# A change to a kernel

A Trainium2 kernel in Tile for eight cores. Each change is traced through the code before it is run; then its result is given, and at the end why.

## The inputs

From the reference program:

~~~python
D_MODEL = 1024
BATCH = 1
SEQ = 256
DEPTH = 2
CTX_LEN = 256
GRID_W = 64
EPS = 1e-6
CONV_W = D_MODEL // 4
CONV_K = 31
MLSTM_DH = 64
MLSTM_W = D_MODEL // 4
MLSTM_HEADS = MLSTM_W // MLSTM_DH
MLSTM_CHUNK = 64
DIFF_DH = 64
DIFF_DV = 2 * DIFF_DH
DIFF_W = D_MODEL // 2
DIFF_HEADS = DIFF_W // DIFF_DV
MIX_W = CONV_W + MLSTM_W + DIFF_W
Q_BLOCK = 128
ROPE_BASE = 10000.0
AXIS_ROT = DIFF_DH // 2
IN_SIZES = (2 * CONV_W, MLSTM_W, MLSTM_W, MLSTM_W, MLSTM_W, 4 * MLSTM_HEADS, 2 * DIFF_HEADS * DIFF_DH, 2 * DIFF_HEADS * DIFF_DH, DIFF_W)
IN_W = sum(IN_SIZES)
PEER_HEADS = 8
PEER_DK = 128
N_KEYS = 128
N_EXPERTS = N_KEYS * N_KEYS
PEER_TOPK = 16
TOKEN_BLOCK = 128
kernel_name = "hybrid_conv_mlstm_diffattn_peer_block"
_drawn_inputs = setup_float32
def setup_float32(seed: int = 0) -> dict:
    key = jax.random.key(0)
    ks = jax.random.split(key, 24)
    f32 = jnp.float32
    def nrm(k, shape, scale):
        return jax.random.normal(k, shape, f32) * scale
    gate_offset = jnp.array([0.0, 3.0, 0.0, 3.0], f32)[None, :, None]
    return {
        "x": nrm(ks[0], (BATCH, SEQ, D_MODEL), 1.0),
        "c": nrm(ks[1], (BATCH, D_MODEL), 1.0),
        "ctx": nrm(ks[2], (BATCH, CTX_LEN, D_MODEL), 1.0),
        "c_ctx": nrm(ks[3], (D_MODEL,), 1.0),
        "ada_w": nrm(ks[4], (DEPTH, D_MODEL, 6 * D_MODEL), 0.5 * D_MODEL ** -0.5),
        "ada_b": nrm(ks[5], (DEPTH, 6 * D_MODEL), 0.02),
        "norm1_g": 1.0 + nrm(ks[6], (DEPTH, D_MODEL), 0.02),
        "norm2_g": 1.0 + nrm(ks[7], (DEPTH, D_MODEL), 0.02),
        "w_in": nrm(ks[8], (DEPTH, D_MODEL, IN_W), D_MODEL ** -0.5),
        "conv_w": nrm(ks[9], (DEPTH, CONV_K, 1, CONV_W), CONV_K ** -0.5),
        "conv_b": nrm(ks[10], (DEPTH, CONV_W), 0.02),
        "conv_ln_g": 1.0 + nrm(ks[11], (DEPTH, CONV_W), 0.02),
        "conv_ln_b": nrm(ks[12], (DEPTH, CONV_W), 0.02),
        "mlstm_gate_b": gate_offset + nrm(ks[13], (DEPTH, 4, MLSTM_HEADS), 0.5),
        "mlstm_norm_g": 1.0 + nrm(ks[14], (DEPTH, MLSTM_DH), 0.02),
        "diff_lambda": nrm(ks[15], (DEPTH, 4, DIFF_DH), 0.1),
        "diff_norm_g": 1.0 + nrm(ks[16], (DEPTH, DIFF_DV), 0.02),
        "w_out": nrm(ks[17], (DEPTH, MIX_W, D_MODEL), MIX_W ** -0.5),
        "peer_wq": nrm(ks[18], (DEPTH, D_MODEL, PEER_HEADS * PEER_DK), D_MODEL ** -0.5),
        "peer_keys": nrm(ks[19], (DEPTH, PEER_HEADS, 2, N_KEYS, PEER_DK // 2), (PEER_DK // 2) ** -0.5),
        "peer_u": nrm(ks[20], (DEPTH, N_EXPERTS, D_MODEL), D_MODEL ** -0.5),
        "peer_v": nrm(ks[21], (DEPTH, N_EXPERTS, D_MODEL), PEER_HEADS ** -0.5),
        "final_g": 1.0 + nrm(ks[22], (D_MODEL,), 0.02),
    }
def setup_float32(seed=0):
    import zlib
    import numpy as np
    out = dict(_drawn_inputs(seed))
    spreads = {}
    factors = {'norm1_g': 5.138,
     'norm2_g': 4.378,
     'conv_b': 7.519,
     'conv_ln_g': 8.0,
     'conv_ln_b': 8.0,
     'mlstm_norm_g': 8.0,
     'diff_lambda': 8.0,
     'diff_norm_g': 7.298,
     'final_g': 2.828}
    for name, (base, spread) in spreads.items():
        noise = np.random.default_rng([zlib.crc32(name.encode()), seed]).standard_normal(out[name].shape)
        drawn = base * np.exp(spread * noise) if base else spread * noise
        out[name] = jnp.asarray(drawn.astype(out[name].dtype))
    for name, factor in factors.items():
        out[name] = (out[name] * factor).astype(out[name].dtype)
    return out
def setup_inputs():
    return {k: jnp.asarray(v).astype(jnp.bfloat16) for k, v in setup_float32(0).items()}
~~~

## The kernel

This version passes the check below. Parts that the changes do not touch are left out, as marked.

~~~python
import math
import numpy as np
import ml_dtypes
from concourse import mybir
import concourse.bass as bass
from concourse.kernels.custom_comms.mesh import (
    tile_mesh_allgather_device,
    tile_mesh_alltoall_device,
)
A = mybir.AluOpType
AF = mybir.ActivationFunctionType
AX = mybir.AxisListType
f32 = mybir.dt.float32
bf = mybir.dt.bfloat16
# ... lines 15 to 83 left out
def bc(ap, shape):
    return ap.to_broadcast(shape)
# ... lines 86 to 88 left out
def _kernel(tc, ins, outs):
    nc = tc.nc
    V, S, T, G = nc.vector, nc.scalar, nc.tensor, nc.gpsimd
# ... lines 92 to 94 left out
    with tc.sbuf_pool(name="cp", bufs=1) as C, tc.sbuf_pool(name="wp", bufs=1) as W, \
# ... lines 96 to 99 left out
        def pu(dt=f32, w=512):
            return PS.tile([128, w], dt, name="pu", tag="pu", bufs=2)
# ... lines 102 to 142 left out
        ident = C.tile([128, 128], bf, name="ident")
        nc.scalar.dma_start(out=ident[:], in_=con["id"][:, :])
# ... lines 145 to 159 left out
        rows = C.tile([98, 128], bf, name="rows")
        G.memset(rows[:], 0.0)
# ... lines 162 to 173 left out
        def addrows(key, ap2d, eng=G):
            n = ap2d.shape[0]
            eng.dma_start(out=rows[pos[0]:pos[0] + n, :], in_=ap2d)
# ... lines 177 to 188 left out
        G.dma_start(out=rows[64:66, 0:32], in_=ins["conv_b"][:, :])
        RO["cb"] = 64
        G.dma_start(out=rows[96:98, 0:64], in_=ins["mlstm_norm_g"][:, :])
# ... lines 192 to 222 left out
        def make_wif(l):
            tg = fh()
            tv = tg[:, 0:256].rearrange("p (k q c) -> p k q c", q=2, c=16)
            for q in range(2):
                G.tensor_tensor(tv[:, :, q], wins[l][:, :, 544:560],
                                bc(fl[:, 6 + 16 * q:22 + 16 * q].unsqueeze(1), [128, 8, 16]), A.mult)
            ws = sm(16)
            V.tensor_reduce(ws[:].rearrange("p (k q) -> p k q", q=2), tv, AX.X, A.add)
            wif = wt([128, 8, 128], bf, "wif", "wif")
            G.tensor_copy(wif[:].rearrange("p k (q c) -> p k q c", q=2),
                          bc(ws[:].rearrange("p (k q) -> p k q", q=2).unsqueeze(3), [128, 8, 2, 64]))
            wifs[l] = wif
# ... lines 235 to 237 left out
        code = pkt[:, 680:734].bitcast(i32)
# ... lines 239 to 308 left out
        def u_fill(l, n, engs="VS"):
            for _ in range(n):
                i = unext[l]
                if i >= 16:
                    return
                if UT[l] is None:
                    UT[l] = wt([128, 8, 2048], bf, "UT", "UT")
                u_load(l, i + 1)
                unext[l] += 1
                pt = pu(bf, 1024)
                for k in range(8):
                    T.transpose(pt[:, 128 * k:128 * k + 128], ust[l, i][:, 128 * k:128 * k + 128], ident[:])
                dst = UT[l][:, :, 128 * i:128 * i + 128]
                src = pt[:].rearrange("p (k j) -> p k j", k=8)
                if engs[i % len(engs)] == "V":
                    V.tensor_copy(dst, src)
                else:
                    S.activation(dst, src, AF.Copy)
                if i not in ublk:
                    u_load(l, uld[l] + 1)
        cp_ = pu(bf, 1024)
        T.transpose(cp_[:, 0:16], crow[:], ident[0:16, 0:16])
# ... lines 331 to 336 left out
        V.reciprocal(sg[:], sg[:])
        V.tensor_tensor(sg[:], sg[:], cT[:], A.mult)
        s4 = C.tile([128, 4, 8], f16, name="s4")
        sgv = sg[:].rearrange("p (v k) -> p v k", v=2)
        V.tensor_copy(s4[:, 0:2, :], sgv)
        V.tensor_tensor(s4[:, 2:4, :], sgv, s4[:, 0:2, :], A.subtract)
        xT = C.tile([128, 2, 8, 32], f32, name="xT")
        xp = pu(bf, 1024)
        for k in range(8):
            T.transpose(xp[:, 64 * k:64 * k + 64], xin[:, 128 * k:128 * k + 128], ident[0:64, 0:64])
        V.tensor_copy(xT[:].rearrange("p h k u -> p k h u"), xp[:, 0:512].rearrange("p (k h u) -> p k h u", k=8, h=2))
        ion = C.tile([128, 128], i32, name="ion")
        G.iota(ion[:], pattern=[[1, 128]], base=0, channel_multiplier=0)
        ix = C.tile([128, 128, 8], f16, name="ix")
        G.tensor_copy(ix[:], bc(ion[:].unsqueeze(2), [128, 128, 8]))
        bd = C.tile([128, 128], bf, name="bd")
        G.memset(bd[:], 0.0)
        G.memset(bd[0:64, 0:64], 1.0)
        G.memset(bd[64:128, 64:128], 1.0)
        UB = C.tile([128, 2, 284], f16, name="UB")
        G.memset(UB[:], 0.0)
        w1 = C.tile([64, 512], f32, name="w1")
        G.memset(w1[32:64, :], 1.0)
        w2 = C.tile([64, 512], f32, name="w2")
        G.memset(w2[0:32, :], 1.0 / 32)
        vS = C.tile([128, 4, 65], f16, name="vS")
        G.memset(vS[:], 1.0)
        id16 = C.tile([128, 128], f16, name="id16")
        G.tensor_copy(id16[:], ident[:])
        vec = C.tile([128, 98], f32, name="vec")
        def vcol(key, l, n):
            return vec[:, RO[key] + l * n:RO[key] + (l + 1) * n]
        def rsq(out, in_, scale, n):
            t = sm(n)
            S.activation(t[:], in_, AF.Ln, scale=scale, bias=eps[:])
            S.activation(out, t[:], AF.Exp, scale=-0.5)
        def pstat(xv, nh, eng="S"):
            NT = 32 * nh
            sq = fr(bf, 1024)
            sqv = sq[:, 0:8 * NT].rearrange("p (h k u) -> p h k u", k=8, u=32)
            if eng == "S":
                S.activation(sqv, xv, AF.Square)
            else:
                V.tensor_tensor(sqv, xv, xv, A.mult)
            pss = pu()
            for k in range(8):
                T.matmul(pss[:, 0:NT].rearrange("p (h u) -> p h u", h=nh), lhsT=onesb[:], rhs=sqv[:, :, k, :],
                         start=(k == 0), stop=(k == 7))
            rs = sm(64)
            rsq(rs[:, 0:NT], pss[:, 0:NT], 1.0 / 1024, NT)
            return rs[:, 0:NT].rearrange("p (h u) -> p h u", h=nh)
        def rep_k(ap, nh):
            return [bc(ap[:, h, :].unsqueeze(1), [128, 8, 32]) for h in range(nh)]
        modS = {}
        modc = [C.tile([128, 6, 2], f32, name="mod%d" % l) for l in range(2)]
        def mod_mm(l):
            pm = pu()
            for ct in range(6):
                for k in range(8):
                    T.matmul(pm[:, 4 * ct:4 * ct + 4], lhsT=ada[l, k // 4][:, k % 4, 128 * ct:128 * ct + 128],
                             rhs=s4[:, :, k], start=(k == 0), stop=(k == 7))
            mod = modc[l]
            pv = pm[:, 0:24].rearrange("p (c v) -> p c v", v=4)
            V.tensor_tensor(mod[:], pv[:, :, 0:2], bc(abT[:, 6 * l:6 * l + 6].unsqueeze(2), [128, 6, 2]), A.add)
            V.tensor_tensor(mod[:], pv[:, :, 2:4], mod[:], A.add)
            gather([mod[:].rearrange("p c v -> p (c v)")])
        def warm(n):
            b = pu()
            for _ in range(n):
                T.matmul(b[:].rearrange("p (a b) -> p a b", b=8), lhsT=id16[:], rhs=ix[:, 0:64, :], start=True, stop=True)
        def mchunk(l, m):
            return modT[l][:, 8 * m:8 * m + 8, :].rearrange("p k v -> p v k")
        A1 = [None, None]
        A2 = [None, None]
        def make_A(l, which=(0, 1)):
            for q, (nm, lst, m) in enumerate((("n1", A1, 1), ("n2", A2, 4))):
                if q not in which:
                    continue
                t = C.tile([128, 2, 8], f32, name="A_%s%d" % (nm, l))
                V.scalar_tensor_tensor(t[:], mchunk(l, m), 1.0, bc(vcol(nm, l, 8).unsqueeze(1), [128, 2, 8]),
# ... lines 417 to 423 stand in the diff
            V.tensor_tensor(xnv[:, h], xT[:, h], rep_k(rs0, 2)[h], A.mult)
# ... lines 425 to 431 stand in the diff
        warm(8)
        hTt = {}
# ... lines 434 to 444 stand in the diff
            cw4 = sm(256, bf)
            pc = pu()
            for l in range(2):
                G.tensor_copy(cw4[0:32, 128 * l:128 * l + 128].rearrange("p (g c) -> p g c", g=4),
                              bc(cwr[:, l, :].unsqueeze(1), [32, 4, 32]))
                T.matmul(pc[:, 32 * l:32 * l + 32], lhsT=cw4[0:32, 128 * l:128 * l + 128], rhs=ident[0:32, 0:32],
                         start=True, stop=True)
            wsel = sm(16)
            for g in range(4):
                V.tensor_copy(wsel[32 * g:32 * g + 32, :].rearrange("p (l j) -> p l j", l=2),
                              pc[32 * g:32 * g + 32, 0:64].rearrange("p (l j g) -> p l j g", l=2, g=4)[:, :, :, g])
            for l in range(2):
                CW[l] = wt([128, 8, 128], bf, "CW", "CW%d" % l)
                V.tensor_tensor(CW[l][:], bc(em.unsqueeze(1), [128, 8, 128]),
                                bc(wsel[:, 8 * l:8 * l + 8].unsqueeze(2), [128, 8, 128]), A.mult)
        gsel = C.tile([128, 4, 16], f32, name="gsel")
        ifb = C.tile([128, 4], f32, name="ifb")
        nlam = C.tile([128, 2], f32, name="nlam")
        gd = C.tile([128, 2], f32, name="gd")
        def make_ifb():
            V.tensor_scalar(cbm[:], vec[:, RO["cb"]:RO["cb"] + 2], fl[:, 2:3], None, A.mult)
            for l in range(2):
                for q in range(2):
                    V.tensor_tensor(gsel[:, 2 * l + q, :], gb[:, 16 * l:16 * l + 16],
                                    fl[:, 6 + 16 * q:22 + 16 * q], A.mult)
            V.tensor_reduce(ifb[:], gsel[:], AX.X, A.add)
        def make_small():
            lpr = fh()
            dlv = dl[:].rearrange("p (a b d) -> p a b d", a=4, b=2)
            V.tensor_tensor(lpr[:].rearrange("p (a d) -> p a d", a=4), dlv[:, :, 0, :], dlv[:, :, 1, :], A.mult)
            lsum = sm(4)
            V.tensor_reduce(lsum[:], lpr[:].rearrange("p (a d) -> p a d", a=4), AX.X, A.add)
            lex = sm(4)
            S.activation(lex[:], lsum[:], AF.Exp)
            for l in range(2):
                li = 0.8 - 0.6 * math.exp(-0.3 * l)
                V.tensor_tensor(nlam[:, l:l + 1], lex[:, 2 * l + 1:2 * l + 2], lex[:, 2 * l:2 * l + 1], A.subtract)
                V.tensor_scalar(nlam[:, l:l + 1], nlam[:, l:l + 1], -li, None, A.add)
                V.tensor_scalar(gd[:, l:l + 1], vcol("dng", l, 1), 1.0 - li, None, A.mult)
        KT = [None, None]
        def make_keys(l):
            KT[l] = wt([128, 8, 128], bf, "KT", "KT")
            kp = pu(bf, 1024)
            for h in range(8):
                T.transpose(kp[:, 128 * h:128 * h + 128], keyr[l][:, h, :, :].rearrange("p a d -> p (a d)"), ident[:])
            S.activation(KT[l][:], kp[:].rearrange("p (h n) -> p h n", h=8), AF.Copy)
        def mod_hl(xnv, nh, h0, Am, shc, hi, lo):
            for h in range(nh):
                V.tensor_tensor(xnv[:, h], xnv[:, h], bc(Am[:, h0 + h].unsqueeze(2), [128, 8, 32]), A.mult)
                V.tensor_tensor(xnv[:, h], xnv[:, h], bc(shc[:, h0 + h].unsqueeze(2), [128, 8, 32]), A.add)
                S.activation(hi[:, h], xnv[:, h], AF.Copy)
                V.tensor_tensor(lo[:, h], xnv[:, h], hi[:, h], A.subtract)
        def modnorm(xv, nh, h0, Am, shc, hi, lo):
            xa = fr()
            xav = xa[:, 0:256 * nh].rearrange("p (h k u) -> p h k u", k=8, u=32)
            sq = fr(bf, 1024)
            sqv = sq[:, 0:256 * nh].rearrange("p (h k u) -> p h k u", k=8, u=32)
            S.activation(sqv, xv, AF.Square)
            for h in range(nh):
                V.tensor_tensor(xav[:, h], xv[:, h], bc(Am[:, h0 + h].unsqueeze(2), [128, 8, 32]), A.mult)
            pss = pu()
            NT = 32 * nh
            for k in range(8):
                T.matmul(pss[:, 0:NT].rearrange("p (h u) -> p h u", h=nh), lhsT=onesb[:], rhs=sqv[:, :, k, :],
                         start=(k == 0), stop=(k == 7))
            rs = sm(64)
            rsq(rs[:, 0:NT], pss[:, 0:NT], 1.0 / 1024, NT)
            rv = rs[:, 0:NT].rearrange("p (h u) -> p h u", h=nh)
            for h in range(nh):
                V.tensor_tensor(xav[:, h], xav[:, h], bc(rv[:, h].unsqueeze(1), [128, 8, 32]), A.mult)
                V.tensor_tensor(xav[:, h], xav[:, h], bc(shc[:, h0 + h].unsqueeze(2), [128, 8, 32]), A.add)
                S.activation(hi[:, h], xav[:, h], AF.Copy)
            for h in range(nh):
                V.tensor_tensor(lo[:, h], xav[:, h], hi[:, h], A.subtract)
        hs0 = wt([128, 2, 2, 8, 32], f16, "hs", "GS", 2)
        make_A(0, (0,))
        mod_hl(xnv, 2, 0, A1[0], mchunk(0, 0), hs0[:, 0], hs0[:, 1])
        gather([hs0[:, a, hf].rearrange("p k u -> p (k u)") for hf in range(2) for a in range(2)])
        win_rest(after(hs0[0:1, 1, 1, 7, 31:32]))
        ld(out=dl[:], in_=ins["diff_lambda"][:, :, :].rearrange("l g h -> (l g h)").partition_broadcast(128))
# ... lines 525 to 546 left out
        def snd_begin(s):
            if s.l not in srt:
                srt[s.l] = wt([128, 4, 8, 4, 32], f16, "sr", "GS", 2)
            s.snd, s.rcv = srt[s.l][:, 2 * s.hf], srt[s.l][:, 2 * s.hf + 1]
            begin([s.rcv.rearrange("p r a t -> p r (a t)")])
# ... lines 552 to 560 left out
        def p_qk(s):
            s.pQK = ps()[:, 0:256]
            proj(s, s.pQK, lambda k: s.w[:, k, 0:128], [0, 1], True, True)
# ... lines 564 to 592 left out
        def m_rope(s):
            pSw = pu()
# ... lines 595 to 604 left out
        def m_scan(s):
# ... lines 606 to 612 left out
            on = bc(one1[0:64, :], [64, 256])
            ze = bc(zer1[0:64, :], [64, 256])
# ... lines 615 to 625 left out
        def m_scan2(s):
            c0 = s.c0
            Bn, c_, nf, nb, ze, init, keep = s.scan
            V.tensor_tensor_scan(nf, c_, ze, init(2), A.max, A.max)
            V.tensor_tensor_scan(nb[:, ::-1], c_[:, ::-1], ze, init(3), A.max, A.max)
            keep(2, nf[:, 255:256])
            keep(3, nb[:, 0:1])
            if s.q:
                nfs = fh()
                S.mul(nfs[32:64, :], nf[32:64, :], fl[32:64, 4:5])
                V.scalar_tensor_tensor(w2[32:64, c0:c0 + 256], nb[32:64, :], fl[32:64, 5:6], nfs[32:64, :], A.mult, A.add)
                s.mt = fh()
                V.scalar_tensor_tensor(s.mt[32:64, :], w2[32:64, c0:c0 + 256], -32.0, Bn[32:64, :], A.mult, A.add)
# ... lines 639 to 687 left out
                else:
                    V.tensor_copy(dst, u16[0:32, 0:256])
        def m_emt(s):
            pm4 = pu()
            for i in range(2):
                T.matmul(pm4[:, i:i + 1], lhsT=s.mt[32:33, 128 * i:128 * i + 128], rhs=one1[32:33, :],
                         start=True, stop=True)
            s.emt = sm(4)
            S.activation(s.emt[:, 0:2], pm4[:, 0:2], AF.Exp, scale=-1.0)
        def m_weight(s, j0):
            if j0 == 0:
                s.mP = wt([128, 4 if s.hf else 2, 256], f16, "mP", "mP%d" % s.hf)
            pD, pSm = ps(), ps()
            inseg = s.hf == 0 or j0 == 2
            t = slice(s.c0, s.c0 + 256)
            for z in range(2):
                j = j0 + z
                o = pD[:, 256 * z:256 * z + 256]
                T.matmul(o, lhsT=w1[:, 128 * j:128 * j + 128], rhs=w2[:, t], start=True, stop=not inseg)
                if inseg:
                    T.matmul(o, lhsT=ident[:], rhs=mkt[:, z, :], start=False, stop=True)
                T.matmul(pSm[:, 256 * z:256 * z + 256], lhsT=mkT[:, 128 * j:128 * j + 128], rhs=s.mqT, start=True, stop=True)
            dj = fr()
            S.activation(dj[:], pD[:], AF.Exp)
            V.tensor_tensor(s.mP[:, j0:j0 + 2, :].rearrange("p j t -> p (j t)"), pSm[:], dj[:], A.mult)
        def m_trans(s):
            s.PT = wt([128, 2 * (s.hf + 1), 256], f16, "PT", "PT%d" % s.hf)
            for i in range(2):
                pt = pu(f16, 1024)
                for kt in range(s.nk // 128):
                    T.transpose(pt[:, 128 * kt:128 * kt + 128], s.pr[i][:, 128 * kt:128 * kt + 128], id16[:])
                src = pt[:, 0:s.nk].rearrange("p (k q) -> p k q", q=128)
                dst = s.PT[:, :, 128 * i:128 * i + 128]
                if i % 2 == 0:
                    V.tensor_copy(dst, src)
                else:
                    S.activation(dst, src, AF.Copy)
        def slot(s, j):
            return s.snd[:, :, j, :]
        def pview(ap):
            return ap.rearrange("p (s u) -> p s u", s=8)
        def m_conv(s):
            s.pCO = ps()
            for j in range(8):
                T.matmul(s.pCO[:, 0:256], lhsT=CW[s.l][:, j, :], rhs=UB[:, s.hf, 4 * j:4 * j + 256],
                         start=(j == 0), stop=(j == 7))
            S.activation(slot(s, 1), pview(s.pCO[:, 0:256]), AF.Identity, bias=cbm[:, s.l:s.l + 1])
            pOg = pu()
            T.matmul(pOg[:, 0:256], lhsT=em[64:96, :], rhs=s.oS[64:96, :], start=True, stop=True)
            S.activation(slot(s, 2), pview(pOg[:, 0:256]), AF.Copy)
        def m_out(s):
            pN = ps()
            n = 2 * (s.hf + 1)
            for i in range(2):
                for j in range(n):
                    T.matmul(pN[:, 65 * i:65 * i + 65], lhsT=s.mP[:, j, 128 * i:128 * i + 128], rhs=vS[:, j, :],
                             start=(j == 0), stop=(j == n - 1))
            pO = s.pCO[:, 256:512]
            for kt in range(n):
                T.matmul(pO, lhsT=vd[:, kt, :], rhs=s.PT[:, kt, :], start=(kt == 0), stop=(kt == n - 1))
            pNv = pN[:, 0:130].rearrange("p (i c) -> p i c", c=65)
            den = sm(4)
            S.activation(den[:, 0:2], pNv[:, :, 64], AF.Abs)
            V.tensor_tensor(den[:, 0:2], den[:, 0:2], s.emt[:, 0:2], A.max)
            V.reciprocal(den[:, 0:2], den[:, 0:2])
            h2m = fh(f16, 512)
            h2v = h2m[:, 0:256].rearrange("p (i g e) -> p i g e", g=2, e=64)
            for g in range(2):
                V.tensor_tensor(h2v[:, :, g, :], pNv[:, :, 0:64], bc(den[:, 0:2].unsqueeze(2), [128, 2, 64]), A.mult)
            S.activation(slot(s, 3), pview(pO), AF.Copy)
            s.h2v = h2v
        def m_out2(s):
            h2v = s.h2v
            ph = pu(f16, 1024)
            for i in range(2):
                T.transpose(ph[:, 128 * i:128 * i + 128], h2v[:, i, :, :].rearrange("p g e -> p (g e)"), id16[:])
            V.tensor_scalar(slot(s, 0), pview(ph[:, 0:256]), fl[:, 3:4], None, A.mult)
            a2a(s.snd.rearrange("p s a t -> p s (a t)"))
        NT = 32
        def t_stat(s):
# ... lines 768 to 776 stand in the diff
            rv = s.rcv.rearrange("p (h s) a t -> p h s a t", s=2)
            V.scalar_tensor_tensor(odv, rv[:, :, 1, 3, :], nlam[:, l:l + 1], rv[:, :, 0, 3, :], A.mult, A.add)
            sq = fh(bf, 512)
            s.sq2 = sq2 = fh()
            V.tensor_tensor(sq[:, 2 * NT:6 * NT], od[:, 0:4 * NT], od[:, 0:4 * NT], A.mult)
            S.activation(sq2[:, 0:2 * NT].rearrange("p (q t) -> p q t", q=2), s.yc, AF.Square)
            S.activation(sq[:, 0:2 * NT].rearrange("p (q t) -> p q t", q=2), s.hsm, AF.Square)
            V.tensor_copy(sq2[:, 2 * NT:4 * NT].rearrange("p (q t) -> p q t", q=2), s.yc)
            s.pst = pst = ps()
            T.matmul(pst[:, 2 * NT:6 * NT], lhsT=onesb[:], rhs=sq[:, 2 * NT:6 * NT], start=True, stop=True)
            for q in range(2):
                T.matmul(pst[:, 6 * NT:7 * NT], lhsT=ones[:], rhs=sq2[:, (2 + q) * NT:(3 + q) * NT],
                         start=(q == 0), stop=(q == 1))
            for q in range(2):
                T.matmul(pst[:, 7 * NT:8 * NT], lhsT=ones[:], rhs=sq2[:, q * NT:(q + 1) * NT],
                         start=(q == 0), stop=(q == 1))
            T.matmul(pst[:, 0:2 * NT], lhsT=bd[:], rhs=sq[:, 0:2 * NT], start=True, stop=True)
        def t_mix(s):
            l, pst, od, sq2 = s.l, s.pst, s.od, s.sq2
            rs = fh()
            mu = sm(32)
            mu2 = sm(32)
            s.mix = mix = wt([128, 8, NT], f16, "mix", "mix", 2)
            ez = fh()
            S.activation(ez[:, 2 * NT:4 * NT].rearrange("p (q t) -> p q t", q=2), s.og, AF.Exp, scale=-1.0)
            S.activation(rs[:, 2 * NT:6 * NT], pst[:, 2 * NT:6 * NT], AF.Ln, scale=1.0 / 128, bias=eps[:])
            S.activation(rs[:, 2 * NT:6 * NT], rs[:, 2 * NT:6 * NT], AF.Exp, scale=-0.5)
            V.tensor_scalar(mu[:], pst[:, 6 * NT:7 * NT], 1.0 / 256, None, A.mult)
            V.tensor_tensor(mu2[:], mu[:], mu[:], A.mult)
            V.scalar_tensor_tensor(mu2[:], pst[:, 7 * NT:8 * NT], 1.0 / 256, mu2[:], A.mult, A.subtract)
            V.tensor_scalar(mu2[:], mu2[:], 0.0, None, A.max)
            S.activation(rs[:, 6 * NT:7 * NT], mu2[:], AF.Ln, bias=eps[:])
            S.activation(rs[:, 6 * NT:7 * NT], rs[:, 6 * NT:7 * NT], AF.Exp, scale=-0.5)
            S.activation(rs[:, 0:2 * NT], pst[:, 0:2 * NT], AF.Ln, scale=1.0 / 64, bias=eps[:])
            S.activation(rs[:, 0:2 * NT], rs[:, 0:2 * NT], AF.Exp, scale=-0.5)
            z = fh()
            zv = z[:, 0:2 * NT].rearrange("p (q t) -> p q t", q=2)
            ycs = sq2[:, 2 * NT:4 * NT].rearrange("p (q t) -> p q t", q=2)
            V.tensor_tensor(zv, ycs, bc(mu[:].unsqueeze(1), [128, 2, NT]), A.subtract)
            V.scalar_tensor_tensor(mix[:, 4:8, :].rearrange("p h t -> p (h t)"), od[:, 0:4 * NT], gd[:, l:l + 1],
                                   rs[:, 2 * NT:6 * NT], A.mult, A.mult)
            V.tensor_tensor(zv, zv, bc(rs[:, 6 * NT:7 * NT].unsqueeze(1), [128, 2, NT]), A.mult)
            for q in range(2):
                V.tensor_scalar(zv[:, q, :], zv[:, q, :], vcol("clg", l, 2)[:, q:q + 1], vcol("clb", l, 2)[:, q:q + 1],
                                A.mult, A.add)
            S.activation(ez[:, 0:2 * NT], z[:, 0:2 * NT], AF.Exp, scale=-1.0)
            S.activation(ez[:, 0:4 * NT], ez[:, 0:4 * NT], AF.Ln, bias=one1[:])
            S.activation(ez[:, 0:4 * NT], ez[:, 0:4 * NT], AF.Exp, scale=-1.0)
            hr = fh()
            hrv = hr[:, 0:2 * NT].rearrange("p (q t) -> p q t", q=2)
            V.tensor_tensor(hrv, s.hsm, rs[:, 0:2 * NT].rearrange("p (q t) -> p q t", q=2), A.mult)
            V.scalar_tensor_tensor(mix[:, 2:4, :].rearrange("p q t -> p (q t)"), hr[:, 0:2 * NT], vcol("mng", l, 1),
                                   ez[:, 2 * NT:4 * NT], A.mult, A.mult)
            V.tensor_tensor(mix[:, 0:2, :], zv, ez[:, 0:2 * NT].rearrange("p (q t) -> p q t", q=2), A.mult)
        def resid(s, pd, m, n0=0, n1=8):
            l, h = s.l, s.hf
            tmp = fh()
            tv = tmp[:, 0:32 * (n1 - n0)].rearrange("p (k u) -> p k u", u=32)
            V.tensor_tensor(tv, pd, bc(mchunk(l, m)[:, h, n0:n1].unsqueeze(2), [128, n1 - n0, 32]), A.mult)
            V.tensor_tensor(xT[:, h, n0:n1], xT[:, h, n0:n1], tv, A.add)
        def t_out(s):
            l, mix = s.l, s.mix
            py = ps()
            for ks in ((4, 5, 6, 7), (2, 3), (0, 1)):
                for d in range(8):
                    for k in ks:
                        T.matmul(py[:, NT * d:NT * d + NT], lhsT=wo[l][k // 4][:, k % 4, 128 * d:128 * d + 128], rhs=mix[:, k, :],
                                 start=(k == 4 and d == 0), stop=(k == 1 and d == 7))
            resid(s, py[:, 0:256].rearrange("p (k u) -> p k u", k=8), 2)
            _tap("xm%d%d" % (l, s.hf), xT[:, s.hf])
        def h2_begin(s):
            if s.l == 0:
                if 0 not in h2Tt:
                    h2Tt[0] = wt([128, 2, 8, 8, 32], f16, "h2T", "X3")[:]
                s.h2T = h2Tt[0][:, s.hf]
            else:
                s.h2T = slot9([128, 8, 8, 32], f16, "h2T", "W0")
            begin([s.h2T.rearrange("p r k u -> p r (k u)")])
        def h2_send(s):
            s.h2 = wt([128, 2, 1, 8, 32], f16, "h2", "h2", 2)
# ... lines 857 to 866 left out
        def H(s, n, eng="S"):
            for _ in range(n):
# ... lines 869 to 872 left out
                while unext[s.l] <= i:
                    u_fill(s.l, 1, "VS")
# ... lines 875 to 926 left out
        def e_top(s):
# ... lines 928 to 931 left out
            for z in range(2):
                en = fh()
                V.scalar_tensor_tensor(en[:].bitcast(i32).rearrange("p (r n) -> p r n", n=128),
                                       psc[z][:, 0:128 * HG].bitcast(i32).rearrange("p (r n) -> p r n", n=128), -128,
                                       bc(ion[:].unsqueeze(1), [128, HG, 128]), A.bitwise_and, A.bitwise_or)
# ... lines 937 to 942 left out
            for a in range(2):
                S.activation(itx[a][:].rearrange("p (j h k) -> p j h k", h=HG, k=16),
                             bc(itv[:, :, a, :].rearrange("p h j -> p j h").unsqueeze(3), [128, 16, HG, 16]), AF.Copy)
        def e_cand(s):
# ... lines 947 to 950 left out
            for a0, na, nbb in CAND:
                o = cv[:, :, c0_:c0_ + na * nbb].rearrange("p h (a b) -> p h a b", b=nbb)
                V.tensor_tensor(o, bc(stv[:, :, 0, a0:a0 + na].unsqueeze(3), [128, HG, na, nbb]),
                                bc(stv[:, :, 1, 0:nbb].unsqueeze(2), [128, HG, na, nbb]), A.add)
                c0_ += na * nbb
            V.scalar_tensor_tensor(cv.bitcast(i32), cv.bitcast(i32), -256,
                                   bc(code.unsqueeze(1), [128, HG, NCAND]), A.bitwise_and, A.bitwise_or)
# ... lines 958 to 963 left out
            V.tensor_tensor(gxv, bv, bc(bv[:, :, 0:1], [128, HG, 16]), A.subtract)
# ... lines 965 to 973 left out
            V.tensor_tensor(X3[:, 2, :].rearrange("p (h k) -> p h k", k=16), gxv,
                            bc(gs[:, 0:HG].unsqueeze(2), [128, HG, 16]), A.mult)
            for a in range(2):
                eq = fh(f16, 512)
                e3 = eq[:].rearrange("p (j m z) -> p j m z", j=16, z=8)
                V.tensor_tensor(e3, bc(abf[:, HK * a:HK * a + HK].rearrange("p (m z) -> p m z", z=8).unsqueeze(1), [128, 16, HK // 8, 8]),
                                bc(ix[:, 0:16, :].unsqueeze(2), [128, 16, HK // 8, 8]), A.is_equal)
# ... lines 981 to 986 left out
        def e_sel(s):
            _tap("X3%d%d" % (s.l, s.hf), s.X3[:])
            pid3 = pu()
            for q in range(3):
                for g in range(NG):
                    T.matmul(pid3[HK * g:HK * g + HK, NT * q:NT * q + NT], lhsT=s.X3[:, q, :],
                             rhs=id16[:, NT * g:NT * g + NT], start=True, stop=True)
            s.K3 = M.tile([128, 3, NT], f16, name="K3", tag="K3", bufs=2)
            V.tensor_copy(s.K3[:], pid3[:, 0:3 * NT].rearrange("p (q t) -> p q t", q=3))
        def wmul(s):
            for n0 in range(0, 16, 4):
                av = s.act[:, n0:n0 + 4, :].rearrange("p i (r u) -> p i r u", u=32)
                V.tensor_tensor(av, av, s.GR[:, :, n0:n0 + 4, :].rearrange("p r i u -> p i r u"), A.mult)
        def g_chunk(s, c4):
            if c4 == 0:
                s.GS = wt([128, 128, 32], f16, "GSt", "GS", 2)
            tb = 8 * c4
            Ae = fr(f16, 1024)
            Be = fr(f16, 1024)
            Av = Ae[:].rearrange("p (i t) -> p i t", t=8)
            Bv = Be[:].rearrange("p (i t) -> p i t", t=8)
            def kc(q):
                return bc(s.K3[:, q, tb:tb + 8].unsqueeze(1), [128, 128, 8])
            V.tensor_tensor(Av, kc(0), ix[:], A.is_equal)
            V.tensor_tensor(Bv, kc(1), ix[:], A.is_equal)
            V.tensor_tensor(Av, Av, kc(2), A.mult)
            s.AB = Av, Bv
        def g_mm(s, c4):
            Av, Bv = s.AB
            for b2 in range(2):
                pg = ps()
                for t in range(4):
                    T.matmul(pg[:, 128 * t:128 * t + 128], lhsT=Bv[:, :, 4 * b2 + t], rhs=Av[:, :, 4 * b2 + t],
                             start=True, stop=True)
                tt = 8 * c4 + 4 * b2
                S.activation(s.GS[:, :, tt:tt + 4].rearrange("p i t -> p t i"),
                             pg[:].rearrange("p (t i) -> p t i", t=4), AF.Copy)
        def g_send(s):
            a2a(s.GS[:].rearrange("p (s i) u -> p s (i u)", s=8))
        def pr_begin(q0, q1):
            PR = wt([128, 8, 2 * (q1 - q0), 32], f16, "PR", "GR", 2)
            begin([PR[:].rearrange("p r d t -> p r (d t)")])
            return PR
        def out_piece(s, qs, fill=()):
            nd = 2 * len(qs)
            q0 = min(qs)
            PO = wt([128, 8, nd, 32], f16, "PO", "GS", 2)
            for q in qs:
                for d in range(2):
                    pd = ps()
                    for i in range(16):
                        T.matmul(pd[:, 0:256], lhsT=Vq[s.l, q][:, i, 128 * d:128 * d + 128],
                                 rhs=s.act[:, i, :], start=(i == 0), stop=(i == 15))
                    dst = PO[:, :, 2 * (q - q0) + d, :]
                    src = pd[:, 0:256].rearrange("p (s u) -> p s u", u=32)
                    if d % 2 == 0:
                        V.tensor_copy(dst, src)
                    else:
                        S.activation(dst, src, AF.Copy)
            a2a(PO[:].rearrange("p s d t -> p s (d t)"))
        def in_piece(s, PR, q0, q1):
            nd = 2 * (q1 - q0)
            pdl = ps()
            for r in range(8):
                T.matmul(pdl[:, 0:32 * nd], lhsT=id16[:], rhs=PR[:, r].rearrange("p d t -> p (d t)"),
                         start=(r == 0), stop=(r == 7))
            resid(s, pdl[:, 0:32 * nd].rearrange("p (k u) -> p k u", u=32), 5, 2 * q0, 2 * q1)
        def next_begin(hf):
            t = wt([128, 8, 2, 8, 32], f16, "hT", H_TAG[1][0] if hf == 0 else "X1")
            hTt[1, hf] = t
            begin([t[:, :, a].rearrange("p r k u -> p r (k u)") for a in range(2)])
        def next_h(hf):
            hs = wt([128, 2, 1, 8, 32], f16, "hs1", "h2", 2)
            modnorm(xT[:, hf:hf + 1], 1, hf, A1[1], mchunk(1, 0), hs[:, 0], hs[:, 1])
            gather([hs[:, a, 0].rearrange("p k u -> p (k u)") for a in range(2)])
        c, x = half(0, 0), half(0, 1)
        snd_begin(c)
        hv_begin(c)
        gate = after(c.hT[0:1, 7, 1, 7, 31:32])
        load_wo(0, gate)
        hv_begin(x)
        p_if(c)
        g_if(c)
        p_qk(c)
        p_m(c)
# ... lines 1072 to 1119 stand in the diff
        h2_begin(c)
        t_out(c)
        make_keys(0)
        h2_send(c)
        t_stat(x)
        gate = after(c.h2T[0:1, 7, 7, 31:32])
        load_ada(1, 0, gate)
        load_ada(1, 1)
        load_v(0, 2)
        load_v(0, 3)
        h2_begin(x)
        e_q(c)
        t_mix(x)
        e_begin(c)
        e_begin(x)
        H(c, 2)
        e_scores(c)
        t_out(x)
        H(c, 2)
        h2_send(x)
        e_top(c)
        H(c, 4)
        mod_begin(1)
        H(c, 2)
        e_q(x)
        e_scores(x)
        mod_mm(1)
        make_A(1)
        gate = after(x.h2T[0:1, 7, 7, 31:32])
        load_v(0, 0, gate)
        load_v(0, 1)
        load_win(1)()
        load_keys(1)
        gr_begin(c)
        H(c, 4)
        e_cand(c)
        H(c, 2)
        e_sel(c)
        x.raw = True
        for c4 in range(4):
            g_chunk(c, c4)
            H(x, 1)
            g_mm(c, c4)
        e_top(x)
        e_cand(x)
        g_send(c)
        H(x, 3)
        gelu(c, 8)
        gelu(x, 16)
        gr_begin(x)
        H(x, 4)
        e_sel(x)
        for c4 in range(4):
            g_chunk(x, c4)
            H(x, 2)
            g_mm(x, c4)
        wmul(c)
        g_send(x)
        H(x, 16)
        S.preload_act_table_set("natural_log_exp_and_others")
        PRc = pr_begin(0, 4)
        u_load(1, 3)
        make_wif(1)
        out_piece(c, (2, 3, 0, 1))
        wmul(x)
        PRx = pr_begin(2, 4)
        out_piece(x, (2, 3))
        in_piece(c, PRc, 0, 4)
        next_begin(0)
        next_h(0)
        PRy = pr_begin(0, 2)
        ublk.clear()
        u_fill(1, 2, "VS")
        out_piece(x, (0, 1))
        c1 = half(1, 0)
        hv_begin(c1)
        p_if(c1)
        p_qk(c1)
        p_m(c1)
        in_piece(x, PRx, 2, 4)
# ... lines 1200 to 1207 left out
        m_scan2(c1)
        m_val(c1)
        u_fill(1, 2, "VS")
# ... lines 1211 to 1220 left out
        p_qk(x)
# ... lines 1222 to 1226 left out
        m_scan2(x)
# ... lines 1228 to 1232 left out
        u_fill(1, 3, "VS")
        m_emt(x)
        m_weight(x, 0)
        m_softn(x)
        m_weight(x, 2)
# ... lines 1238 to 1243 left out
        u_fill(1, 3, "VS")
        t_stat(x)
        u_fill(1, 2, "VS")
        t_mix(x)
# ... lines 1248 to 1250 left out
        u_fill(1, 3, "VS")
# ... lines 1252 to 1287 left out
        V.tensor_tensor(xov, xv, bc(rs[:, 0].unsqueeze(1), [128, 8, 32]), A.mult)
        ob = fh(bf, 512)
        obv = ob[:, 0:256].rearrange("p (k t) -> p k t", k=8)
        V.tensor_tensor(obv, xov, bc(vcol("fg", 0, 8).unsqueeze(2), [128, 8, 32]), A.mult)
        pf = ps(bf, 1024)
        for k in range(8):
            T.transpose(pf[0:32, 128 * k:128 * k + 128], obv[:, k, :], ident[:])
# ... lines 1295 to 1298 left out
~~~

## The check

Each version is built for the chip and then run in the instruction-level simulator with its race detector on. The run must end, and the outputs must be finite and agree with the reference within bounds. A version can fail by a data race, a semaphore race, a deadlock, NaN or inf, wrong values, a read of memory that it has not written, or a refusal by the build. The simulator fills memory that was never written with NaN and refuses most reads of bytes that still belong to an earlier tile. Tile gives a tile its slot at its first write; tiles of one tag take their slots in the order in which the code first writes them, while other ready work may be reordered; a deadlock over slots is found when the kernel is built. The race detector takes semaphore waits and drains, with what follows from them, as order. Queue order serves between TensorE's matmuls and transposes, except in the row-tile case below; on another engine it does not order a compute instruction's write after an earlier compute instruction's read, whatever the distance. It also counts as data races, when nothing orders them, two engines on one PSUM bank and 32-partition quadrant, reads included; two matmuls from different row tiles of one tiling mode into one bank and quadrant; and two Pool instructions in which different Q7 cores both read or both write the same 16 partitions, the cores being counted from each operand's start partition. A wait on an engine's compute instruction covers its earlier compute instructions. Most reads of SBUF or PSUM bytes last written under another tensor's name are refused, padding included.

## Change 1, to the kernel above

~~~diff
--- before.py
+++ after.py
@@ -417,7 +417,6 @@
                                        A.add, A.mult)
                 lst[l] = t
         rs0 = pstat(xT[:], 2, "V")
-        make_wif(0)
         xn = fr()
         xnv = xn[:].rearrange("p (h k u) -> p h k u", k=8, u=32)
         for h in range(2):
@@ -425,7 +424,13 @@
         ap_ = pu(bf, 1024)
         T.transpose(ap_[:, 0:12], abr[:], ident[0:12, 0:12])
         V.tensor_copy(abT[:], ap_[:, 0:12])
+        V.tensor_copy(rows[64:66, 32:128].rearrange("p (g c) -> p g c", g=3), bc(rows[64:66, 0:32].unsqueeze(1), [2, 3, 32]))
+        V.tensor_copy(rows[96:98, 64:128], rows[96:98, 0:64])
+        vp = pu(bf, 1024)
+        T.transpose(vp[:, 0:98], rows[:], ident[0:98, 0:98])
+        V.tensor_copy(vec[:], vp[:, 0:98])
         mod_mm(0)
+        make_wif(0)
         gate = after(modc[0][0:1, 0, 0:1])
         gate(pkt[0:1, 0:1])
         ld(out=pkt[:], in_=con["pk"][bass.ds(pid, 1), :, :].rearrange("o p k -> (o p) k"))
@@ -434,11 +439,6 @@
         for hf in range(2):
             hTt[0, hf] = wt([128, 8, 2, 8, 32], f16, "hT", H_TAG[0][hf])
         begin([hTt[0, hf][:, :, a].rearrange("p r k u -> p r (k u)") for hf in range(2) for a in range(2)])
-        V.tensor_copy(rows[64:66, 32:128].rearrange("p (g c) -> p g c", g=3), bc(rows[64:66, 0:32].unsqueeze(1), [2, 3, 32]))
-        V.tensor_copy(rows[96:98, 64:128], rows[96:98, 0:64])
-        vp = pu(bf, 1024)
-        T.transpose(vp[:, 0:98], rows[:], ident[0:98, 0:98])
-        V.tensor_copy(vec[:], vp[:, 0:98])
         CW = [None, None]
         cbm = C.tile([128, 2], f32, name="cbm")
         def make_conv():
@@ -768,9 +768,9 @@
             l = s.l
             s.p1 = p1 = ps()
             p1v = p1[:, 0:6 * NT].rearrange("p (q a t) -> p q a t", q=2, a=3)
-            for q in range(2):
-                for rr in range(4):
-                    T.matmul(p1v[:, q], lhsT=id16[:], rhs=s.rcv[:, 4 * q + rr, 0:3, :], start=(rr == 0), stop=(rr == 3))
+            rq = s.rcv.rearrange("p (q r) a t -> p q r a t", q=2)
+            for rr in range(4):
+                T.matmul(p1v, lhsT=id16[:], rhs=rq[:, :, rr, 0:3, :], start=(rr == 0), stop=(rr == 3))
             s.hsm, s.yc, s.og = p1v[:, :, 0, :], p1v[:, :, 1, :], p1v[:, :, 2, :]
             s.od = od = fh()
             odv = od[:, 0:4 * NT].rearrange("p (h t) -> p h t", h=4)
@@ -1072,48 +1072,48 @@
         g_qk(c)
         m_scan(c)
         m_copy(c)
+        m_scan2(c)
         m_scores(c)
         m_conv_in(c)
         p_if(x)
-        m_scan2(c)
         m_soft(c)
         m_val(c)
         g_if(x)
         m_softn(c)
+        p_qk(x)
         m_emt(c)
         m_weight(c, 0)
         m_trans(c)
         m_conv(c)
-        p_qk(x)
         m_out(c)
         p_m(x)
         g_qk(x)
         m_out2(c)
         m_rope(x)
         m_scan(x)
+        m_scan2(x)
         m_copy(x)
         m_val(x)
         m_scores(x)
         m_conv_in(x)
-        m_scan2(x)
+        m_emt(x)
+        m_weight(x, 0)
         m_soft(x)
-        u_fill(0, 2, "VS")
+        u_fill(0, 1, "VS")
         snd_begin(x)
         gate = after(c.rcv[0:1, 7, 3, 31:32])
         load_wq(0, gate)
         load_keys(0)
-        make_small()
-        m_emt(x)
+        m_weight(x, 2)
         m_softn(x)
-        m_weight(x, 0)
         t_stat(c)
-        m_weight(x, 2)
         m_trans(x)
-        t_mix(c)
         m_conv(x)
         m_out(x)
+        make_small()
         u_fill(0, 1, "VS")
         m_out2(x)
+        t_mix(c)
         gate = after(x.rcv[0:1, 7, 3, 31:32])
         u_load4(0, "X4", gate)
         u_load4(0, "X5")
~~~

### Trace

1. The hunks in order.
 - Setup: `make_wif(0)` moves from after `pstat` to after `mod_mm(0)`. It touches `wins[0]`, `fl` and the fh, sm and wif tags.
 - The `rows` fix-ups, `vp` and `vec` move ahead of `mod_mm(0)`, so the pu order becomes ap_, vp, pm.
 - `t_stat`: eight matmuls into `p1v` become four, with `rq` as the moving operand.
 - Schedule: `m_scan2`, `p_qk(x)`, `m_emt(x)` and `m_weight(x, ...)` move earlier. One `u_fill(0, 2)` becomes `u_fill(0, 1)`. `make_small()` moves below `m_out(x)`, and `t_mix(c)` moves below `m_out2(x)`.

2. Does `make_wif(0)` at its new place still have its inputs? It reads `wins[l][:, :, 544:560]` and `fl`, which it read earlier before. It still stands ahead of the `pkt` load, and nothing printed between the old and new place writes either. Its `sm(16)` now comes after `rs0` is consumed by `rep_k`. The first printed consumers, `p_if` and so on, come after `gather` of `hs0`. This closes.

3. Is `rows` complete when the moved transpose reads it? `G.memset(rows[:], 0.0)` and the DMAs, such as `G.dma_start(out=rows[64:66, 0:32], ...)`, come at lines 160 to 191. The block now skips over `mod_mm(0)`, the gate, the `pkt` load, `warm(8)` and `begin`. None of these writes `rows`. `vec` is first read in `make_A(0, (0,))`, still later. The rotation of pu with two buffers runs ap_, vp, pm; each is emptied by a V copy or add ahead of the next wait, so there is no cycle.

4. Do the merged matmuls keep shape and accumulation? `s.rcv` is `[128, 8, 4, 32]`. `rq[:, :, rr, 0:3, :]` is `[128, 2, 3, 32]` with steps 512, 32, 1. For rr=0 it takes ranks 0 and 4; for rr=1, ranks 1 and 5; for rr=3, ranks 3 and 7. The output `p1v` is the same shape over 192 contiguous fp32 columns, 768 bytes, inside one bank. The old code summed 4q+rr over rr for each q, which are the same terms. By the Trainium skill's PSUM page, a start clears the bits over the whole bank and quadrants. Here one start at rr=0 opens both halves and nothing else opens a group in that tile. The a and t steps also fold into one run of 96. The values are right.

5. Do the moved `m_scan2` calls have `s.scan`? Both stay behind their own `m_scan`, since the order is `m_scan(x)`, `m_scan2(x)`, `m_copy(x)`. `m_emt(x)` reads `s.mt`, set in `m_scan2(x)`. `m_weight(x, 0)` follows `m_copy(x)` and `m_scores(x)`, and `m_weight(x, 2)` follows that and finds `s.mP`. The bodies of `m_copy` and `m_scores` are left out, so who writes `mkT` is not settled here.

6. What does `make_small()` produce, and who reads it? Its loop writes `V.tensor_tensor(nlam[:, l:l + 1], ...)` and `V.tensor_scalar(gd[:, l:l + 1], ...)`. `nlam` is a bare `C.tile([128, 2], f32, name="nlam")` with no memset printed. The new order is `load_keys(0)`, `m_weight(x, 2)`, `m_softn(x)`, `t_stat(c)`, `m_trans(x)`, `m_conv(x)`, `m_out(x)`, `make_small()`.

7. `t_stat(c)` has l=0 and issues `V.scalar_tensor_tensor(odv, rv[:, :, 1, 3, :], nlam[:, l:l + 1], rv[:, :, 0, 3, :], A.mult, A.add)`. That reads `nlam[:, 0:1]`, 128 partitions of 4 bytes. In the old order `make_small()` stood two helper calls before it (`m_emt(x)`, `m_softn(x)`, `m_weight(x, 0)` also between) and supplied the column. Now the first write is traced after the read. Could Tile reorder the write in front? No: dependencies follow traced order, so the later write becomes a write after a read, held behind it. No other printed line writes `nlam`; the removed call was the one that served this read. The tile has not even had a first write, hence no slot with data.

8. Is `gd` hit as well? `t_mix(c)` reads `gd[:, l:l + 1]`, and it now follows `m_out2(x)`, after `make_small()`. That part is sound.

9. Remaining places. `pQK` of x is now held across `m_weight(c, 0)` and `m_conv(c)`, and `p1` and `pst` of c across `m_conv(x)` and `m_out(x)`. The ps and fh counts are left out, so a slot cycle is possible but not shown. The smaller `u_fill` is made up by `while unext[s.l] <= i` in `H`.

10. Weighing: the read of `nlam` before any write in step 7 holds on every schedule, whereas slot pressure is only possible. The forecast is a refusal of a read of never-written memory at `t_stat(c)`. If it were executed instead, the NaN fill would spread into `od` and the mix.

Verdict before the run: it reads memory that it has not written, or goes out of bounds (chance of passing: 3 in 100).

### Result

The version read memory that it had not written, or went out of bounds.

~~~text
concourse.bass_interp.WorkerFailure: Worker process crashed during simulation: 3 (exit code 1), 5 (exit code 1), 6 (exit code 1), 7 (exit code 1), 8 (exit code 1)
Worker 3 raised RuntimeError: Attempt to read data for sbuf tensor nlam_317 (id: 53) accessed memory that's uninitialized
(The other workers' errors are in this exception's `raised`, and on stderr.)
~~~

## Trying a fix

Step 7 of the trace found this fault. The tensor `nlam_317` of worker 3 is the tile `nlam`, read by `t_stat(c)` before `make_small()` has written it. The call has to come before that read. Directly before `t_stat(c)` is the latest such place.

~~~diff
--- before.py
+++ after.py
@@ -1107,9 +1107,9 @@
         m_weight(x, 2)
         m_softn(x)
+        make_small()
         t_stat(c)
         m_trans(x)
         m_conv(x)
         m_out(x)
-        make_small()
         u_fill(0, 1, "VS")
         m_out2(x)
~~~

Both columns of `nlam` and `gd` are now written before `t_stat(c)` and `t_mix(c)` read them. While `s.emt` of x is held, `lsum` and `lex` join it. The later `t_mix(c)` still holds `p1` and `pst` across `m_out(x)`, with `s.pCO` and `pN` that makes four ps tiles, as many as the old order held. A slot deadlock or an error hidden so far remains the risk, and a pass is likelier. Chance of passing: 80 in 100.

The patched version passed the check.

The run confirms that the order `make_small()`, `t_stat(c)`, `t_mix(c)` cures the fault; the patched version was not run on a chip. The patch gives up only the part of the move that took `make_small()` past `t_stat(c)`, `m_trans(x)`, `m_conv(x)` and `m_out(x)`. The old place, after `load_keys(0)`, would also precede the read. The forecast's remark on `lsum` and `lex` rests on the left-out `sm`, and its count of ps tiles on the left-out `ps`. No run tested the other hunks alone.

## Why change 1 failed

The rule, from the check's text, is that a version can fail by a read of memory that it has not written. Tile keeps dependencies in traced order, so a write traced later waits behind the read instead of feeding it. The kernel before the change was protected by `make_small()` standing before `m_emt(x)` and `t_stat(c)`.

A chip would be harmed too (not run): the code multiplies one half of the differential attention by whatever bytes lie there, so the result could not be relied on.

The trace in hindsight. The forecast was right, by the true cause. Step 7 decided it, with step 6 supplying the missing memset.

Step 7 miscounts: "`make_small()` stood two helper calls before it" is false. In the old order `m_emt(x)`, `m_softn(x)` and `m_weight(x, 0)` stood between, as the step's own parenthesis lists, so `make_small()` was the fourth call before `t_stat(c)`. The miscount does not touch the conclusion.

Step 5 left the writer of `mkT` open and step 9 left slot pressure open, both on left-out lines. The patched version keeps the earlier `m_weight` calls and the longer-held tiles and passes, which shows that `mkT` is written in time there. The failing version itself got through the build, where a slot deadlock would have been found. Step 8 on `gd` holds for the failing order.

To carry over. When a helper call is moved later in a Tile schedule, list every tile that it writes and check that each reader that needs those values, such as a per-partition scalar operand inside another helper, is still traced after it.
